# A change to a kernel

A Trainium2 kernel in Tile. Each change is traced through the code before it is run; then its result is given, and at the end why.

## The inputs

From the reference program:

~~~python
D_MODEL = 1024
BATCH = 1
SEQ = 1024
DEPTH = 1
HEAD_DIM = 64
ROPE_THETA = 10000.0
RMS_EPS = 1e-6
NEG_INF = -1e30
Q_BLOCK = 64
A_HEADS = 8
IDX_HEADS = 8
IDX_DIM = 32
DSA_TOPK_MAX = 256
B_HEADS = 8
B_KV_HEADS = 2
B_GROUP = B_HEADS // B_KV_HEADS
CMP_LEN = 32
CMP_STRIDE = 16
CMP_HIDDEN = 128
SLC_LEN = 64
SLC_TOPN = 16
WINDOW = 512
N_GROUPS = 4
EXPERTS_PER_GROUP = 8
N_EXPERTS = N_GROUPS * EXPERTS_PER_GROUP
TOP_K_INNER = 2
D_EXPERT = 256
MOE_BLOCK = 256
IN_SPLITS = (A_HEADS * HEAD_DIM, HEAD_DIM, HEAD_DIM, IDX_HEADS * IDX_DIM, IDX_DIM, IDX_HEADS,
             B_HEADS * HEAD_DIM, 6 * B_KV_HEADS * HEAD_DIM, 3 * B_HEADS, D_MODEL, D_MODEL)
IN_WIDTH = sum(IN_SPLITS)
SPLIT_POINTS = tuple(int(v) for v in np.cumsum(IN_SPLITS)[:-1])
kernel_name = "hybrid_dsa_nsa_hmoe_block"
_drawn_inputs = setup_inputs
def setup_inputs(seed: int = 0) -> dict:
    key = jax.random.key(seed)
    ks = jax.random.split(key, 24)
    def nrm(k, shape, scale):
        return jax.random.normal(k, shape, jnp.float32) * scale
    cmp_in = CMP_LEN * HEAD_DIM
    a_w = A_HEADS * HEAD_DIM
    b_w = B_HEADS * HEAD_DIM
    offs = jax.random.randint(ks[1], (BATCH, 1), 0, 1024, dtype=jnp.int32)
    return {
        "x": nrm(ks[0], (BATCH, SEQ, D_MODEL), 1.0),
        "positions": offs + jnp.arange(SEQ, dtype=jnp.int32)[None, :],
        "norm_mix": 1.0 + nrm(ks[2], (DEPTH, D_MODEL), 0.02),
        "w_in": nrm(ks[3], (DEPTH, D_MODEL, IN_WIDTH), D_MODEL ** -0.5),
        "pe_k": nrm(ks[4], (DEPTH, CMP_LEN, HEAD_DIM), 0.1),
        "w1_k": nrm(ks[5], (DEPTH, cmp_in, CMP_HIDDEN), cmp_in ** -0.5),
        "w2_k": nrm(ks[6], (DEPTH, CMP_HIDDEN, HEAD_DIM), CMP_HIDDEN ** -0.5),
        "pe_v": nrm(ks[7], (DEPTH, CMP_LEN, HEAD_DIM), 0.1),
        "w1_v": nrm(ks[8], (DEPTH, cmp_in, CMP_HIDDEN), cmp_in ** -0.5),
        "w2_v": nrm(ks[9], (DEPTH, CMP_HIDDEN, HEAD_DIM), CMP_HIDDEN ** -0.5),
        "w_br_a": nrm(ks[10], (DEPTH, a_w, D_MODEL), a_w ** -0.5),
        "w_br_b": nrm(ks[11], (DEPTH, b_w, D_MODEL), b_w ** -0.5),
        "w_out": nrm(ks[12], (DEPTH, D_MODEL, D_MODEL), D_MODEL ** -0.5),
        "norm_ffn": 1.0 + nrm(ks[13], (DEPTH, D_MODEL), 0.02),
        "w_group": nrm(ks[14], (DEPTH, D_MODEL, N_GROUPS), D_MODEL ** -0.5),
        "b_group": nrm(ks[15], (DEPTH, N_GROUPS), 0.01),
        "w_expert": nrm(ks[16], (DEPTH, D_MODEL, N_EXPERTS), D_MODEL ** -0.5),
        "b_expert": nrm(ks[17], (DEPTH, N_EXPERTS), 0.01),
        "w_gate_up": nrm(ks[18], (DEPTH, N_EXPERTS, D_MODEL, 2 * D_EXPERT), D_MODEL ** -0.5),
        "w_down": nrm(ks[19], (DEPTH, N_EXPERTS, D_EXPERT, D_MODEL), D_EXPERT ** -0.5),
        "norm_final": 1.0 + nrm(ks[20], (D_MODEL,), 0.02),
    }
def setup_inputs(seed=0):
    import zlib
    import numpy as np
    out = dict(_drawn_inputs(seed))
    spreads = {}
    factors = {'norm_mix': 3.276,
     'pe_k': 5.996,
     'b_group': 64.0,
     'b_expert': 21.233,
     'norm_final': 8.713,
     'pe_v': 5.172,
     'norm_ffn': 4.67}
    for name, (base, spread) in spreads.items():
        noise = np.random.default_rng([zlib.crc32(name.encode()), seed]).standard_normal(out[name].shape)
        drawn = base * np.exp(spread * noise) if base else spread * noise
        out[name] = jnp.asarray(drawn.astype(out[name].dtype))
    for name, factor in factors.items():
        out[name] = (out[name] * factor).astype(out[name].dtype)
    return out
~~~

## The kernel

This version passes the check below. Parts that the changes do not touch are left out, as marked.

~~~python
import math
from contextlib import ExitStack
import numpy as np
import concourse.bass as bass
import concourse.tile as tile
from concourse import mybir
from concourse.masks import make_identity
F32 = mybir.dt.float32
F32R = mybir.dt.float32r
BF = mybir.dt.bfloat16
I32 = mybir.dt.int32
U32 = mybir.dt.uint32
AF = mybir.ActivationFunctionType
OP = mybir.AluOpType
AX = mybir.AxisListType
PSUM = bass.MemoryType.PSUM
DRAM = bass.MemoryType.DRAM
P = 128
S = 1024
D = 1024
NT = S // P
KD = D // P
EPS = 1e-6
NEG = -1e30
NCAU = -2e38
SENT = -3e38
TOPK = 256
NCOUNT = 7
NCM = 7
NH, NH2 = 2, 2
NX, NXN = 4, 3
RATE = (1, 2)
# ... lines 33 to 41 stand in the diff
NL = 2
FMODE = "aaaaadad"
FSEQ = tuple(("ATCS".index(w[0]), int(w[1])) for w in "A0 A1 A2 T0 A3 C0 S0 T1 A4 A5 C1 S1 T2 A6 A7 C2 S2 T3 C3 S3".split())
PF = 3
LO = "dpppppp"
CP0 = 3
QND = range(8)
STO = 0
VAD = 1
FOLD = 1
NGT, NWR, NWH = 6, 2, 2
GE, WOC, WBE = "sp", 1, "sp"
DVN = (0, 1, 2)
HSP = 8
MST = 7
WHEN = (((1, 1, (0, 2)), (4, 2, (0, 1)), (5, 2, (0, 3)), (2, 1, (0, 7)), (3, 1, (1, 1)), (0, 0, (1, 5))),
        ((1, 1, (0, 2)), (4, 2, (0, 1)), (5, 2, (0, 3)), (2, 1, (0, 7)), (3, 1, (1, 1)), (0, 0, (1, 5)), (4, 1, (1, 7))))
END = ((2, 1), (5, 2), (3, 1), (4, 1), (5, 1))
NY = 2
NGH, NGL = 4, 3
NCL = 1
NCE = "pool"
GF = 4
ORDER = (2, 3, 7, 6, 5, 1, 4, 0)
HALVES = ((slice(0, 64), slice(64, 128)), (slice(64, 128), slice(0, 64)))
C_QA, C_KA, C_VA, C_QI, C_KI, C_WI = 0, 512, 576, 640, 896, 928
C_QB, C_KV, C_GB, C_GA, C_GTB, C_END = 936, 1448, 2216, 2240, 3264, 4288
TWO_PI_1, TWO_PI_2 = 6.25, 0.03125
_R = 2 * math.pi - 6.28125
TWO_PI_3 = float(np.float32(math.ldexp(round(math.ldexp(_R, 21)), -21)))
TWO_PI_4 = float(np.float32(_R - TWO_PI_3))
MAGIC = 1.5 * 2.0 ** 23
def tk_const():
    from statistics import NormalDist
    nd = NormalDist()
    o = np.zeros((P, 3, 6), np.float32)
    for t in range(2, NT):
        for p in range(P):
            n = t * P + p + 1
            z = nd.inv_cdf(1 - (TOPK - 4.5) / n)
            o[p, :, t - 2] = 1.0 / ((t + 1) * P), z, 1.0 / (n * nd.pdf(z))
    return o.reshape(P, 18)
def r32(ap):
    return ap.bitcast(F32R)
def f32(ap):
    return ap.bitcast(F32)
def emit(tc, A):
    nc = tc.nc
    es = ExitStack()
    pe, dve, act, pool, sp = nc.tensor, nc.vector, nc.scalar, nc.gpsimd, nc.sync
    def mkpool(stack, name, bufs=1, **kw):
        return stack.enter_context(tc.tile_pool(name=name, bufs=bufs, **kw))
    dram = mkpool(es, "dram", space=DRAM)
    cst = mkpool(es, "cst", side="left")
    def rsqrt(pl, out, v, w=1, bufs=2):
        i = pl.tile([P, w], I32, name="rsq_i", bufs=bufs)
        z = pl.tile([P, w], F32, name="rsq_z", bufs=bufs)
        u = pl.tile([P, w], F32, name="rsq_u", bufs=bufs)
        y = i.bitcast(F32)
        dve.tensor_scalar(i, v.bitcast(I32), 1, None, op0=OP.logical_shift_right)
        dve.tensor_scalar(i, i, -1.0, float(0x5F3759DF), op0=OP.mult, op1=OP.add)
        for it in range(2):
            if w == 1:
                dve.scalar_tensor_tensor(z, y, v, y, op0=OP.mult, op1=OP.mult)
            else:
                dve.tensor_tensor(z, y, y, op=OP.mult)
                dve.tensor_tensor(z, z, v, op=OP.mult)
            if it == 0:
                dve.tensor_scalar(u, z, 0.375, -1.25, op0=OP.mult, op1=OP.add)
                dve.tensor_tensor(u, u, z, op=OP.mult)
                dve.scalar_tensor_tensor(y, u, 1.875, y, op0=OP.add, op1=OP.mult)
            else:
                dve.tensor_scalar(u, z, -0.5, 1.5, op0=OP.mult, op1=OP.add)
                dve.tensor_tensor(out, u, y, op=OP.mult)
    st2 = cst.tile([P, 6], F32, name="st2")
    dve.memset(st2, 0.0)
    act.activation(st2, st2, AF.Square)
    ident = cst.tile([P, P], F32, name="ident")
    make_identity(nc, ident)
    identr = cst.tile([P, P], F32R, name="identr")
# ... lines 122 to 148 left out
    def load_chunk(cols, eng):
        W = sum(n for _, n in cols)
# ... lines 151 to 170 left out
    def prefetch(n=1):
        if not coming and chunks:
            coming.append(load_chunk(*chunks.pop(0)))
            coming.append(0)
            coming.append(None)
        while n and coming and coming[1] < KD // 2:
# ... lines 177 to 211 left out
    def rope(pl, out, src, t, H, half, eng=(nc.vector, nc.vector)):
# ... lines 213 to 216 left out
        a = pl.tile([P, H, 2, half], F32, name=f"ra{H}_{half}", bufs=1)
        b = pl.tile([P, H, 2, half], F32, name=f"rb{H}_{half}", bufs=1)
# ... lines 219 to 222 left out
    def list_part(pl, t, j, pos_, bufs=2):
# ... lines 224 to 247 left out
    with ExitStack() as pa:
# ... lines 249 to 252 left out
        def load_x(t):
            xt = xp.tile([P, D], F32, name="xt", bufs=NX)
            sp.dma_start(xt, A["x"][0, t * P:(t + 1) * P, :])
            xts.append(xt)
# ... lines 257 to 267 left out
            pps = ps1.tile([P, 512], F32, name="tr", bufs=2)
# ... lines 269 to 294 left out
        for g in ((0,), (1,), (2, 3), (4, 5), (6, 7)):
# ... lines 296 to 304 left out
            w_ = slice(g[0], g[-1] + 1)
            dve.tensor_scalar(rs[:, w_], ss[:, w_], 1.0 / D, EPS, op0=OP.mult, op1=OP.add)
            rsqrt(rt, rs[:, w_], rs[:, w_], len(g))
            for t in g:
# ... lines 309 to 313 left out
                tr = ps1.tile([P, 1024], F32, name="s2", bufs=2)
# ... lines 315 to 327 left out
                def post(t=t, kd=kd):
                    c = t * P
                    at = (slice(1 + c, 1 + c + P), slice(c, c + P))
                    tr = ps1.tile([P, 512], F32, name="tr", bufs=2)
                    for j in range(2):
                        pe.transpose(tr[:, j * P:(j + 1) * P], kd[:, j].rearrange("p a b -> p (a b)"), ident)
                    for h, (r, o) in enumerate(HALVES):
                        act.copy(T2[0][r, h, at[h]], tr[r, :P])
                        act.copy(T2[0][o, h, at[1 - h]], tr[r, :P])
                    for h, (r, o) in enumerate(HALVES):
                        dve.tensor_copy(T2[1][r, h, at[h]], tr[r, P:2 * P])
                        dve.tensor_copy(T2[1][o, h, at[1 - h]], tr[r, P:2 * P])
                late.append(post)
# ... lines 341 to 344 left out
    for j, nm in enumerate(("k", "v")):
        w1.append(w1p.tile([P, 16, P], F32, name=f"w1{nm}"))
# ... lines 347 to 350 left out
    for j, nm in enumerate(("k", "v")):
# ... lines 352 to 361 left out
        tr = ps1.tile([P, 512], F32, name="tr", bufs=2)
# ... lines 363 to 371 left out
        zb_ = ps1.tile([P, 512], F32, name="tr", bufs=2)
# ... lines 373 to 377 left out
        zp = ps1.tile([P, 512], F32, name="tr", bufs=2)
# ... lines 379 to 388 left out
        o2 = ps1.tile([P, 512], F32, name="tr", bufs=2)
# ... lines 390 to 401 left out
    with ExitStack() as pi:
# ... lines 403 to 409 left out
        def keys(g):
            ts_ = slice(g, g + G)
            src = kraw[:, ts_].rearrange("p t (a b) -> p t a b", a=2)
            out = ip.tile(tb, F32, name="qr")
# ... lines 414 to 424 left out
                tr = ps1.tile([P, 512], F32, name="tr", bufs=2)
# ... lines 426 to 430 left out
        for t in range(NT):
# ... lines 432 to 435 left out
            if t % G == G - 1:
                turns.append(keys(t - G + 1))
            if t == G + 1:
                late.append(turns[0])
            for j in range(2):
                if 0 <= t - CP0 - j < 2:
                    late.append(lambda t=t, j=j: (compress_pe, compress_bias)[t - CP0 - j](j))
        for j in range(2):
            late.append(lambda j=j: compress_in(j))
        late.append(turns[1])
        for j in range(2):
            late.append(lambda j=j: compress_out(j))
# ... lines 448 to 450 left out
    def index_units(ip):
        def split(t):
            r = []
            for g in range(2):
# ... lines 455 to 458 left out
                r.append(qs)
            return r
        def trans(qss):
            r = []
            for g, qs in enumerate(qss):
                qT = ip.tile([P, 4, P], F32R, name="qT", bufs=3)
                tr = ps1.tile([P, 512], F32, name="tr", bufs=2)
# ... lines 466 to 468 left out
                r.append(qT)
# ... lines 470 to 474 left out
        for t in range(2, NT):
# ... lines 476 to 478 left out
            for h in range(8):
                s2 = ps1.tile([P, 1024], F32, name="s2", bufs=2)
                for c in range(0, n, 512):
                    w_ = min(512, n - c)
                    pe.matmul(s2[:, c:c + w_], qT[h // 4][:, h % 4], kist[:, c:c + w_], start=True, stop=True)
# ... lines 484 to 506 left out
    with ExitStack() as pk:
# ... lines 508 to 511 left out
        def qstack(srcs, t, c):
            def post():
                n = len(srcs)
                tr = ps1.tile([P, 512], F32, name="tr", bufs=2)
                for j, (_, src) in enumerate(srcs):
# ... lines 517 to 520 left out
                for j, (br, _) in enumerate(srcs):
                    qTs = []
                    for x, (r, o) in enumerate(HALVES):
                        qTs.append(kq.tile([P, 2, P], F32R, name=f"qTs{x}"))
                        act.activation(qTs[x][r], trv[r, j], AF.Copy)
                    for x, (r, o) in enumerate(HALVES):
# ... lines 527 to 529 left out
            later[1].append(post)
        def kpost(kr, t):
            tr = ps1.tile([P, 512], F32, name="tr", bufs=2)
# ... lines 533 to 536 left out
            for x, (r, o) in enumerate(HALVES):
                act.activation(kB[x][r, :, 0, cs], trv[r], AF.Copy, scale=0.125)
            for x, (r, o) in enumerate(HALVES):
                dve.scalar_tensor_tensor(kB[x][r, :, 1, cs], trv[r], 0.125, f32(kB[x][r, :, 0, cs]), op0=OP.mult, op1=OP.subtract)
                (dve.tensor_copy, act.copy)[x](kB[x][o, :, :, cs], kB[x][r, :, :, cs])
        def kapost(ka, t):
            tr = ps1.tile([P, 512], F32, name="tr", bufs=2)
            pe.transpose(tr[:, :P], ka[:, t % 4 - 1:t % 4 + 1].rearrange("p a b -> p (a b)"), ident)
            cs = [slice((t - 1 + x) * P, (t + x) * P) for x in range(2)]
            for x, (r, o) in enumerate(HALVES):
                act.activation(kA[r, 0, cs[x]], tr[r, :P], AF.Copy, scale=0.125)
            for x, (r, o) in enumerate(HALVES):
                dve.scalar_tensor_tensor(kA[r, 1, cs[x]], tr[r, :P], 0.125, f32(kA[r, 0, cs[x]]), op0=OP.mult, op1=OP.subtract)
                (dve.tensor_copy, act.copy)[x](kA[o, :, cs[x]], kA[r, :, cs[x]])
        def roped(ps, t):
            qn = kq.tile([P, 4, 64], F32, name="qn", bufs=4)
            (dve.tensor_copy if t in QND else act.copy)(qn, ps[:, 0:256].rearrange("p (h d) -> p h d", h=4))
            qr = kq.tile([P, 4, 64], F32, name="qr", bufs=4)
            rope(kq, *(x.rearrange("p h (a b) -> p h a b", a=2) for x in (qr, qn)), t, 4, 32, (pool, pool, pool, pool))
            return qn, qr
        def step(t):
            for _ in range(RATE[t % 2]):
                next(units, None)
        for br, c0 in ((1, C_QB), (0, C_QA)):
            for c in range(2):
                hi, lo = next_chunk()
                for t in range(NT):
# ... lines 564 to 567 left out
                    qn, qr = roped(ps, t)
                    if STO:
                        step(t)
                    srcs = [(br, qr)]
                    if br:
                        srcs.append((2, qn))
                    qstack(srcs, t, c)
        for _ in units:
# ... lines 576 to 580 left out
        for t in range(NT):
            ps = project(t, hi, lo, 256)
            _, kr = roped(ps, t)
# ... lines 584 to 592 left out
            if t % 2:
                late.append(lambda ka=ka, t=t: kapost(ka, t))
            later[1].append(lambda kr=kr, t=t: kpost(kr, t))
        flush()
    with ExitStack() as pk:
# ... lines 598 to 601 left out
        with ExitStack() as pt:
# ... lines 603 to 605 left out
            mean, sd, th, lo_, hi_, cl, ch, cnt, t0, t1 = (sm(n) for n in
                ("mean", "sd", "th", "lo_", "hi_", "cl", "ch", "cnt", "t0", "t1"))
# ... lines 608 to 629 left out
            for it in range(NCOUNT):
# ... lines 631 to 643 left out
                if it == 0:
                    dve.tensor_scalar(t0, cnt, -mid, None, op0=OP.add)
                    dve.tensor_tensor(t1, sd, tkc[:, 2], op=OP.mult)
                    dve.tensor_tensor(t0, t0, t1, op=OP.mult)
# ... lines 648 to 650 left out
                else:
# ... lines 652 to 655 left out
                    dve.tensor_tensor(t1, hi_, lo_, op=OP.subtract)
                    dve.tensor_tensor(t1, t1, t0, op=OP.mult)
                    dve.tensor_tensor(th, lo_, t1, op=OP.add)
# ... lines 659 to 662 left out
            okp = ps1.tile([P, 512], F32, name="tr", bufs=2)
# ... lines 664 to 678 left out
                m8 = sm("m8", (P, 8), bufs=2)
                dve.max(m8, y[:, :n])
                t8 = sm("t8", (P, 8), bufs=2)
                dve.tensor_scalar(t8, i8, need[:, t - 2:t - 1], None, op0=OP.is_lt)
                dve.tensor_tensor(m8, m8, t8, op=OP.mult)
                dve.tensor_scalar(t8, t8, -1.0, -SENT, op0=OP.add, op1=OP.mult)
                dve.tensor_tensor(m8, m8, t8, op=OP.add)
                dve.match_replace(y[:, :n], m8, y[:, :n], SENT)
                dve.tensor_scalar(bias[:, soff[t]:soff[t] + n], y[:, :n], -2.5e38, NEG, op0=OP.is_gt, op1=OP.mult)
            fv = nc.values_load(flag[0:1, 0:1], engines=[mybir.EngineType.DVE], min_val=0, max_val=1)
            with tc.If(fv > 0):
                for t in range(2, NT):
                    n = (t + 1) * P
                    y = kt.tile([P, S], F32, name="y", bufs=2)
                    dve.tensor_copy(y[:, :n], sc[:, soff[t]:soff[t] + n])
                    for r in range(TOPK // 8):
                        m8 = sm("m8", (P, 8), bufs=2)
                        dve.max(m8, y[:, :n])
                        dve.match_replace(y[:, :n], m8, y[:, :n], SENT)
                    dve.tensor_scalar(bias[:, soff[t]:soff[t] + n], y[:, :n], -2.5e38, NEG, op0=OP.is_gt, op1=OP.mult)
        for c in range(8):
            hi, lo = next_chunk()
            for m in range(2):
                for n in range(2):
                    ps = ps1.tile([P, 512], F32, name="pj", bufs=2)
                    for k in range(KD):
                        mm3(ps, hi[:, k, m * P:(m + 1) * P], lo[:, k, m * P:(m + 1) * P],
                            hTh[:, k, n * 512:(n + 1) * 512], hTl[:, k, n * 512:(n + 1) * 512], k == 0, k == KD - 1)
                    prefetch()
                    gt = kq.tile([P, 512], F32, name="gt")
                    act.activation(gt, ps, AF.Sigmoid)
                    sp.dma_start(gscr[2 * c + m, :, n * 512:(n + 1) * 512], gt)
    pix.close()
    kp2 = mkpool(pm, "kp2", side="left", reuse_waits="tile")
    vB = kp2.tile([P, NT, 4, 64], F32, name="vB")
    hi, lo = next_chunk()
    for t in range(NT):
        ps = project(t, hi, lo, 256)
        pv = ps[:, :256].rearrange("p (h d) -> p h d", h=4)
        (act.copy if t % 2 else dve.tensor_copy)(vB[:, t], pv)
    flush()
    p1.close()
    pa2 = ExitStack()
    otp = mkpool(pa2, "otp", side="right", reuse_waits="tile")
    oT = [otp.tile([P, 4, S], F32, name=f"oT{b}") for b in range(2)]
    with ExitStack() as pa:
        ap_ = mkpool(pa, "ap", side="left", reuse_waits="tile")
        ps2 = mkpool(pa, "ps2", space=PSUM, reuse_waits="tile")
        cmask = ap_.tile([P, NT, 64], BF, name="cmask")
        dve.memset(cmask, 0.0)
        pool.affine_select(cmask, cmask, pattern=[[P, NT], [-16, 64]], compare_op=OP.is_ge, fill=NEG, base=-31,
                           channel_multiplier=1)
        causal = ap_.tile([P, S], BF, name="causal")
        dve.memset(causal, 0.0)
        dg = causal[:, S - P:]
        pool.affine_select(dg, dg, pattern=[[-1, P]], compare_op=OP.is_ge, fill=NEG, base=0, channel_multiplier=1)
        window = ap_.tile([P, 5 * P], BF, name="window")
        dve.tensor_copy(window, causal[:, S - 5 * P:])
        eg = window[:, :P]
        pool.affine_select(eg, eg, pattern=[[1, P]], compare_op=OP.is_gt, fill=NEG, base=0, channel_multiplier=-1)
        parts = ap_.tile([P, 2, P], BF, name="parts")
        dve.memset(parts, 1.0)
        pool.affine_select(parts[:, 0], parts[:, 0], pattern=[[1, P]], compare_op=OP.is_ge, fill=0.0, base=0, channel_multiplier=-1)
        pool.affine_select(parts[:, 1], parts[:, 1], pattern=[[-1, P]], compare_op=OP.is_gt, fill=0.0, base=0, channel_multiplier=1)
        vrow = ap_.tile([P, 1], F32, name="vrow")
        dve.memset(vrow, 1.0)
        pool.affine_select(vrow, vrow, pattern=[[0, 1]], compare_op=OP.is_ge, fill=0.0, base=-31, channel_multiplier=1)
        ev = [0]
        def evac(out, in_):
            ev[0] += 1
            if ev[0] % 2:
                act.activation(out, in_, AF.Copy)
            else:
                dve.tensor_copy(out, in_)
        CS = pool
        def flat(tr, n):
            ev[0] += 1
            h = ap_.tile([P, 512], F32, name="pth", bufs=NPT)
            return h[:n], (act.copy if EV[ev[0] % len(EV)] else dve.tensor_copy)(h[:n], tr[:n])
        def behind(i, j, sync=False):
# ... lines 759 to 769 stand in the diff
            q = ap_.tile([P, 8, P], F32R, name="q", bufs=4)
            pool.dma_start(q.rearrange("p a b -> p (a b)"), qscr[br, i])
            return q
        def stage(i, q, keys, j0, gate, masked, vidx, avf, first, last, win=False):
            n = (i - j0 + 1) * P
            fold = win and i >= 4 and FOLD
            n_ = n - P if fold else n
            pgs = {}
            st = {}
            def score(h):
                g, hh = divmod(h, 4)
                if hh == 0:
                    st[g] = (ap_.tile([P, 4], F32, name="nm", bufs=4), ap_.tile([P, 4], F32, name="sm_", bufs=4))
                nm, sm_ = st[g]
                kk = keys(h)
                cut = 384 if n == 640 else 512
                s2s = []
                for x in range(2):
                    if n_ > 512 or x == 0:
                        pg = ap_.tile([P, S], F32, name="pg", bufs=NPG)
                    if n > 512 or x == 0:
                        s2 = ps2.tile([P, 1024], F32, name="s2", bufs=2)
                    o_ = 512 * x if n <= 512 else 0
                    p0 = 512 * x if n_ <= 512 else 0
                    pgs[h + x] = pg[:, p0:p0 + n_]
                    s2s.append(s2[:, 512 - cut + o_:])
                cs = [(c, w_) for c, w_ in ((0, min(n, cut)), (cut, n - cut)) if w_ > 0]
                mm = None
                for x in range(2):
                    for c, w_ in cs:
                        mm_, mm = mm, pe.matmul(s2s[x][:, c:c + w_], q()[:, place(h + x)], kk[:, 0, j0 * P + c:j0 * P + c + w_], start=True, stop=False)
                        if mm_:
                            behind(mm, mm_)
                for c, w_ in cs:
                    for x in range(2):
                        r = slice(64 * x, 64 * x + 64)
                        mm_, mm = mm, pe.matmul(s2s[x][:, c:c + w_], q()[r, place(h + x)], kk[r, 1, j0 * P + c:j0 * P + c + w_], start=False, stop=True)
                        behind(mm, mm_)
                mask = bias[:, soff[i]:soff[i] + n] if masked else window if win and i >= 4 else causal[:, S - n:]
                if fold:
                    fr = ap_.tile([P, 2, P], F32, name="fr", bufs=1)
                    nf = ap_.tile([P, 2], F32, name="nf", bufs=2)
                    for x in range(2):
                        y = hh + x
                        dve.tensor_tensor_reduce(fr[:, x], s2s[x][:, :P], mask[:, :P], -1.0, 3e38, op0=OP.add, op1=OP.min, accum_out=nf[:, x:x + 1])
                        dve.tensor_tensor_reduce(pgs[h + x], s2s[x][:, P:n], mask[:, P:], -1.0, 3e38, op0=OP.add, op1=OP.min, accum_out=nm[:, y:y + 1])
                        dg = pgs[h + x][:, n_ - P:]
                        dve.tensor_tensor(dg, dg, fr[:, x], op=OP.min)
                    dve.tensor_tensor(nm[:, hh:hh + 2], nm[:, hh:hh + 2], nf, op=OP.min)
                for x in range(2):
                    pg, y = pgs[h + x], hh + x
                    if not fold:
                        dve.tensor_tensor_reduce(pg, s2s[x][:, :n], mask, -1.0, 3e38, op0=OP.add, op1=OP.min, accum_out=nm[:, y:y + 1])
                    act.activation(pg, pg, AF.Exp, bias=nm[:, y:y + 1], scale=-1.0, accum_out=sm_[:, y:y + 1])
                if h % NB == NB - 2:
                    hb = hh - NB + 2
                    dve.reciprocal(sm_[:, hb:hh + 2], sm_[:, hb:hh + 2])
                    for x in range(NB):
                        h_ = h - NB + 2 + x
                        g2 = 1.0 if gate is None else gat[:, i, gate * 8 + h_:gate * 8 + h_ + 1]
                        pool.tensor_scalar(pgs[h_], pgs[h_], sm_[:, hb + x:hb + x + 1], g2, op0=OP.mult, op1=OP.mult)
            def product(j):
                pts = []
                both = fold and j == i
                def transposes():
                    c = n_ - (i - j + 1) * P
                    for g in range(2):
                        tr = ps2.tile([P, 512], F32, name="tr", bufs=3)
                        for hh in range(4):
                            pe.transpose(tr[:, hh * P:(hh + 1) * P], pgs[4 * g + hh][:, c:c + P], ident)
                        if both:
                            for x in range(2):
                                h = ap_.tile([P, 512], F32, name="pth", bufs=NPT)
                                pts.append((h, dve.tensor_tensor(
                                    h.rearrange("p (a q) -> p a q", a=4), tr.rearrange("p (a q) -> p a q", a=4),
                                    parts[:, x:x + 1].to_broadcast([P, 4, P]), op=OP.mult)))
                        else:
                            pts.append(flat(tr, P))
                def matmuls():
                    if both:
                        av(avf(), lambda g: vidx(g, j0), pts[1::2], False, False)
# ... lines 851 to 857 stand in the diff
            r = {}
            def score():
                s2 = ps2.tile([P, 1024], F32, name="s2", bufs=2)
                sv = s2.rearrange("p (h x n) -> p h x n", h=8, x=2)
                for h in range(8):
                    pe.matmul(sv[:, h], q()[:, place(h)], kc[:, :, h // 4], start=h % 4 == 0, stop=False, skip_group_check=True)
                for g in range(0, 8, 4):
                    pe.matmul(sv[:, g:g + 4, 0], identb, cmask[:, i:i + 1, :].to_broadcast([P, 4, 64]),
                              start=False, stop=True, skip_group_check=True)
                pc = r["pc"] = ap_.tile([P, 8, 64], F32, name="pc", bufs=2)
                mx = ap_.tile([P, 8], F32, name="mx", bufs=2)
                act.activation(pc, sv[:, :, 1], AF.Copy)
                dve.tensor_tensor(pc, sv[:, :, 0], pc, op=OP.add)
                dve.tensor_reduce(mx, pc, axis=AX.X, op=OP.max)
                CS.tensor_tensor(pc, pc, mx[:, :, None].to_broadcast(bc), op=OP.subtract)
                act.activation(pc, pc, AF.Exp)
                dve.tensor_reduce(mx, pc, axis=AX.X, op=OP.add)
                dve.reciprocal(mx, mx)
                dve.tensor_tensor(mx, mx, gat[:, i, 0:8], op=OP.mult)
                if i == 0:
                    dve.tensor_scalar(mx, mx, vrow, None, op0=OP.mult)
                pool.tensor_tensor(pc, pc, mx[:, :, None].to_broadcast(bc), op=OP.mult)
            pts = []
            def transposes():
                for g in range(2):
                    tr = ps2.tile([P, 512], F32, name="tr", bufs=3)
                    for hh in range(4):
                        pe.transpose(tr[:64, hh * P:(hh + 1) * P], r["pc"][:, 4 * g + hh], ident)
# ... lines 886 to 892 stand in the diff
            def __call__(self):
                if self.v is None:
                    self.v = self.f()
                return self.v
        def out(b, i, avf):
            act.activation(oT[b][:, :, i * P:(i + 1) * P], avf().rearrange("p (h q) -> p h q", h=4), AF.Copy)
        stages = []
        for i in ORDER:
            qn, qr, qa = (once(lambda br=br, i=i: load_q(br, i)) for br in (2, 1, 0))
# ... lines 902 to 939 stand in the diff
    rp = mkpool(es, "rp", side="left")
    NE = 32
    iop = rp.tile([P, P], F32, name="iop")
    pool.iota(iop, pattern=[[1, P]], base=0, channel_multiplier=0, allow_small_or_imprecise_dtypes=True)
    ioe = iop[:, :NE]
    iog = rp.tile([P, NE], F32, name="iog")
    pool.iota(iog, pattern=[[1, 4], [0, 8]], base=0, channel_multiplier=0, allow_small_or_imprecise_dtypes=True)
    tid1 = rp.tile([P, NT], F32, name="tid1")
    pool.iota(tid1, pattern=[[P, NT]], base=1, channel_multiplier=1, allow_small_or_imprecise_dtypes=True)
    pad1 = rp.tile([P, 1], F32, name="pad1")
    pool.iota(pad1, pattern=[[0, 1]], base=S + 1, channel_multiplier=1, allow_small_or_imprecise_dtypes=True)
    onesb = rp.tile([P, P], BF, name="onesb")
    dve.memset(onesb, 1.0)
    before = rp.tile([P, P], BF, name="before")
    pool.affine_select(before, onesb, pattern=[[1, P]], compare_op=OP.is_gt, fill=0.0, base=0, channel_multiplier=-1)
    asg = rp.tile([P, NT, 2, NE], F32, name="asg")
    wgt = rp.tile([P, NT, 2], F32, name="wgt")
    posn = rp.tile([P, NT, 2], F32, name="posn")
    tsum = rp.tile([P, NE], BF, name="tsum")
    dve.memset(tsum, 0.0)
    pmg = ExitStack()
    ck = mkpool(es, "ck", bufs=16, side="left", reuse_waits="tile")
    mT = [[ck.tile([P, KD, P], F32R, name="ck") for x in "hl"] for t in range(NT)]
    psm = mkpool(pmg, "psm", space=PSUM, reuse_waits="tile")
    with ExitStack() as pw:
        wb = mkpool(pw, "wb", bufs=2, side="left", reuse_waits="tile")
        oTh = [wb.tile([P, 4, S], F32R, name=f"oTh{b}", bufs=1) for b in range(2)]
        oTl = [wb.tile([P, 4, S], F32R, name=f"oTl{b}", bufs=1) for b in range(2)]
        def load_br(c, bs=(0, 1)):
            r = []
            for b in bs:
                src = A["w_br_a" if b == 0 else "w_br_b"]
                wraw = wb.tile([P, 4, P], F32, name="wraw", bufs=NWR)
                for hf in range(2):
                    dict(sp=sp, act=act, pool=pool)[WBE].dma_start(wraw[64 * hf:64 * hf + 64], dtap(src, 256 * D * hf + P * c, [[D, 64], [64 * D, 4], [1, P]]))
                wh = wb.tile([P, 4, P], F32R, name=f"wh{b}", bufs=NWH)
                wl = wb.tile([P, 4, P], F32R, name=f"wl{b}", bufs=NWH)
                for i in (act.activation(wh, wraw, AF.Copy),
                          dve.tensor_tensor(wl, wraw, f32(wh), op=OP.subtract)):
                    if c == 0:
                        pin(i)
                r.append((wh, wl))
            return r
        whl = []
        pin = tc.keep_in_program_order
        for n in (1, 0):
            ns = slice(n * 512, (n + 1) * 512)
            for b in range(2):
                if n:
                    whl += load_br(0, (b,))
                for k in range(4):
                    pin(act.activation(oTh[b][:, k, ns], oT[b][:, k, ns], AF.Copy))
                    pin(dve.tensor_tensor(oTl[b][:, k, ns], oT[b][:, k, ns], f32(oTh[b][:, k, ns]), op=OP.subtract))
        pa2.close()
        wosp = mkpool(pmg, "wosp", bufs=1, side="right", reuse_waits="tile")
        wo1 = mkpool(pmg, "wo1", bufs=2, side="right", reuse_waits="tile")
        wos = []
        def split_places(pl):
            r = [[pl.tile([P, 512], F32R, name=f"wo{n}{k}{x}", bufs=1) for k in range(4) for x in "hl"] for n in range(2)]
            return [[r[n][2 * k:2 * k + 2] for n in range(2)] for k in range(4)]
        def load_wo(pl, whs):
            k = len(wos)
            wraw = wo1.tile([P, D], F32, name="h2T", bufs=NH) if k < 6 else pl.tile([P, D], F32, name="h2", bufs=NH2)
            pool.dma_start(wraw, A["w_out"][0, k * P:(k + 1) * P, :])
            wos.append(whs[k % 4])
            for n in range(2):
                wh, wl = whs[k % 4][n]
                r = wraw[:, n * 512:(n + 1) * 512]
                act.activation(wh, r, AF.Copy)
                dve.tensor_tensor(wl, r, f32(wh), op=OP.subtract)
        whs1 = split_places(wosp)
        for c in range(8):
            if WOC <= c <= WOC + 3:
                load_wo(wo1, whs1)
            if c:
                whl = load_br(c)
            for n in (1, 0):
                ns = slice(n * 512, (n + 1) * 512)
                ts = []
                for b in range(2):
                    wh, wl = whl[b]
                    gt = wb.tile([P, 512], F32, name="gt2", bufs=NGT)
                    dict(sp=sp, act=act, pool=pool)[GE].dma_start(gt, gscr[8 * b + c, :, ns])
                    ps = psm.tile([P, 512], F32, name="ps", bufs=3)
                    for k in range(4):
                        mm3(ps, wh[:, k, :], wl[:, k, :],
                            oTh[b][:, k, ns], oTl[b][:, k, ns], k == 0, k == 3)
                    dve.tensor_tensor(gt, ps, gt, op=OP.mult)
                    ts.append(gt)
# ... lines 1029 to 1047 left out
    def load_ahead(n, eng=sp):
        for _ in range(n):
            e, c = divmod(len(ahead), 6)
            if e < NE:
                pl, nm = rings[nchunk[0] % len(rings)]
                nchunk[0] += 1
                ahead.append(load_chunk_to(pl.tile([P, 2, 512], F32, name=nm), e, c, eng))
    with ExitStack() as pw:
        wo = mkpool(pw, "wo", bufs=2, side="right", reuse_waits="tile")
        whs2 = split_places(wo)
        while len(wos) < KD:
# ... lines 1059 to 1073 left out
        def square(t, xt, n):
            if n == 0:
                S1[t] = wo.tile([P, 2], F32, name="s1")
                H2[t] = wo.tile([P, D], F32, name="h2", bufs=NH2)
            ns = slice(n * 512, (n + 1) * 512)
            act.activation(H2[t][:, ns], xt[:, ns], AF.Square, accum_out=S1[t][:, n:n + 1])
        def normed(t, xt):
# ... lines 1081 to 1083 left out
            h2, s1 = H2[t], S1[t]
            dve.tensor_tensor(s1[:, 0:1], s1[:, 0:1], s1[:, 1:2], op=OP.add)
            dve.tensor_scalar(s1[:, 0:1], s1[:, 0:1], 1.0 / D, EPS, op0=OP.mult, op1=OP.add)
            r1 = R1[t] = wo.tile([P, 1], F32, name="r1")
            rsqrt(wo, r1, s1[:, 0:1])
# ... lines 1089 to 1099 left out
            tr = psm.tile([P, 512], F32, name="tr", bufs=2)
# ... lines 1101 to 1112 left out
        def router(t):
# ... lines 1114 to 1138 left out
            ng = wo.tile([P, 2], F32, name="ng")
            dve.tensor_scalar(ng[:, 0:1], m8[:, 0:1], -1.0, None, op0=OP.mult)
            dve.tensor_scalar(ng[:, 1:2], v8[:, 0:1], -1.0, None, op0=OP.mult)
            eg = wo.tile([P, 4], F32, name="eg")
            gs = wo.tile([P, 2], F32, name="gs")
            act.activation(eg, lg[:, 0:4], AF.Exp, bias=ng[:, 0:1], accum_out=gs[:, 0:1])
            d2 = wo.tile([P, 2], F32, name="d2")
            act.activation(d2, v8[:, 0:2], AF.Exp, bias=ng[:, 1:2], accum_out=gs[:, 1:2])
# ... lines 1147 to 1150 left out
        def places(t, tt):
# ... lines 1152 to 1156 left out
            for j in range(2):
# ... lines 1158 to 1160 left out
                r.append(list_part(wo, t, j, posn[:, t, j:j + 1]))
# ... lines 1162 to 1165 left out
        X2, XT, LS, TT, RR, S1, R1, H2 = ({} for _ in range(8))
# ... lines 1167 to 1178 left out
        for t in range(NT):
# ... lines 1180 to 1185 left out
            for n in range(2):
                ps = psm.tile([P, 512], F32, name="ps", bufs=3)
                ns = slice(n * 512, (n + 1) * 512)
# ... lines 1189 to 1193 left out
                dve.tensor_tensor(xt[:, ns], ps, xt[:, ns], op=OP.add)
# ... lines 1195 to 1214 left out
    with ExitStack() as pf:
# ... lines 1216 to 1221 left out
        for i in range(NXG):
            xg = ft.tile([P, D], F32, name=f"xg{i}", bufs=1)
            pool.memset(xg, 0.0)
            xgs.append(xg)
# ... lines 1226 to 1233 left out
                tr = psf.tile([P, 512], F32, name="tr", bufs=2)
# ... lines 1235 to 1259 left out
            tr = psf.tile([P, 512], F32, name="at", bufs=2)
# ... lines 1261 to 1265 left out
        def down(aT, dn, w):
            y = ft.tile([P, D], F32, name="y", bufs=NY)
            for n in range(2):
                yp = psf.tile([P, 512], F32, name="yp", bufs=2)
                ns = slice(n * 512, (n + 1) * 512)
                for k in range(2):
                    pe.matmul(yp, aT[:, k], dn[k][:, n], start=k == 0, stop=k == 1)
                if n:
                    act.activation(y[:, ns], yp, AF.Copy, scale=w)
                else:
                    dve.tensor_scalar(y[:, ns], yp, w, None, op0=OP.mult)
# ... lines 1277 to 1281 left out
        def rounds():
# ... lines 1283 to 1287 left out
            with tc.For_i(0, nr, 1):
# ... lines 1289 to 1303 left out
                with tc.For_i(0, NE, 1) as e:
                    W = []
                    for c in range(6):
                        w = load_chunk_to(ft.tile([P, 2, 512], F32, name="y", bufs=NY), e, c)
                        W.append(split(w) if c < 4 else w)
# ... lines 1309 to 1323 left out
        def load_acc():
            xts = [big("x") for _ in range(NT)]
# ... lines 1326 to 1328 left out
        def final(xts, add=None):
# ... lines 1330 to 1341 left out
            def root(b):
                s1 = s1s[b]
                q = r1s[b] = ft.tile([P, 2], F32, name="rs_q", bufs=4)
                pin(dve.tensor_scalar(s1, s1, 1.0 / D, EPS, op0=OP.mult, op1=OP.add))
                pin(act.activation(q, s1, AF.Sqrt))
            def factors(b):
                s1, q = s1s[b], r1s[b]
# ... lines 1349 to 1351 left out
                pin(dve.tensor_tensor(z, z, s1, op=OP.mult))
# ... lines 1353 to 1367 left out
        def keep():
            e, _, dn = late_[1]
            w = lwt[:, col[e]]
            yh, yl = kept[e] = big("yh", F32R), big("yl", F32R)
            for n in range(2):
                yp = psf.tile([P, 512], F32, name="yp", bufs=2)
                ns = slice(n * 512, (n + 1) * 512)
                for k in range(2):
                    pe.matmul(yp, late_[2][:, k], dn[k][:, n], start=k == 0, stop=k == 1)
                act.activation(yh[:, ns], yp, AF.Copy, scale=w)
                dve.scalar_tensor_tensor(yl[:, ns], yp, w, f32(yh[:, ns]), op0=OP.mult, op1=OP.subtract)
        def finish():
# ... lines 1380 to 1384 left out
            def add(t, xt):
                for n in range(2):
                    ns = slice(n * 512, (n + 1) * 512)
                    ps = psf.tile([P, 512], F32, name=("u", "tr")[n], bufs=2)
                    ys = [(sels[e], y) for e, yy in kept.items() for y in yy]
                    for k, (sel, y) in enumerate(ys):
                        pe.matmul(ps, sel[:, t * P:(t + 1) * P], y[:, ns], start=k == 0, stop=k == len(ys) - 1)
                    tc.keep_in_program_order(dve.tensor_tensor(xt[:, ns], ps, xt[:, ns], op=OP.add))
# ... lines 1393 to 1406 left out
        def down_late():
            if late_[1]:
                e, _, dn = late_[1]
# ... lines 1410 to 1429 left out
        for e in range(NE):
            load_ahead(6)
            if e == NE - GF:
                gfin = big("gfin")
                row = io_s = big("iota")
                pool.memset(row, 0.0)
                sp.dma_start(row[0:1, :], dtap(A["norm_final"], 0, [[0, 1], [1, D]]))
                for n in range(2):
                    gp = psf.tile([P, 512], F32, name="at", bufs=2)
                    ns = slice(n * 512, (n + 1) * 512)
                    pe.matmul(gp, ident[:, 0:1].to_broadcast([P, P]), row[:, ns], start=True, stop=True)
                    act.copy(gfin[:, ns], gp)
# ... lines 1442 to 1447 left out
            sg = up(late_[0], [halves.pop((e, c)) for c in range(4)], lambda c: between(e, c))
# ... lines 1449 to 1467 left out
~~~

## The check

Each version is built for the chip and then run in the instruction-level simulator with its race detector on. The run must end, and the outputs must be finite and agree with the reference within bounds. A version can fail by a data race, a semaphore race, a deadlock, NaN or inf, wrong values, a read of memory that it has not written, or a refusal by the build. The simulator fills memory that was never written with NaN and refuses most reads of bytes that still belong to an earlier tile. Tile gives a tile its slot at its first write; tiles of one tag take their slots in the order in which the code first writes them, while other ready work may be reordered; a deadlock over slots is found when the kernel is built.

## Change 1, to the kernel above

~~~diff
--- before.py
+++ after.py
@@ -33,9 +33,8 @@
 RK = 69
 MSE = None
 EV = (1, 0)
-HELD = 0
 NPG = 18
-NPT = 4
+NPT = 5
 NB = 4
 NCR = 10
 NXG = 3
@@ -759,11 +758,15 @@
             cl = mybir.DependencyClass
             tc.add_manual_dep(i.ins, j.ins.name, mybir.DependencyInfo(cl.Sync if sync else cl.NoSync, mybir.DependencyReason.DATA),
                               reason="side by side")
+        row = []
         def av(av, v, pts, first, last):
             a = pe.matmul(av[:64, :], v(0), pts[0][0], start=first, stop=last)
-            behind(a, pts[1][1], True)
+            for j, sync in row:
+                if j is not pts[0][1]:
+                    behind(a, j, sync)
             b = pe.matmul(av[64:, :], v(1), pts[1][0], start=first, stop=last)
             behind(b, a)
+            row[:] = [(b, False)]
         def place(h):
             return h // 4 * 4 + h % 2 * 2 + h % 4 // 2
         def load_q(br, i):
@@ -851,7 +854,7 @@
                         av(avf(), lambda g: vidx(g, j), pts[::2], False, last)
                     else:
                         av(avf(), lambda g: vidx(g, j), pts, first and j == j0, last and j == i)
-                return transposes, matmuls
+                return transposes, matmuls, pts
             return ([lambda h=h: score(h) for h in range(0, 8, 2)], [product(j) for j in range(j0 + (1 if fold else 0), i + 1)])
         def cmp_stage(i, q, avf):
             bc = [P, 8, 64]
@@ -886,7 +889,7 @@
                     pts.append(flat(tr, 64))
             def matmuls():
                 av(avf(), lambda g: vc[:, g], pts, True, False)
-            return [score], [(transposes, matmuls)]
+            return [score], [(transposes, matmuls, pts)]
         class once:
             def __init__(self, f):
                 self.f, self.v = f, None
@@ -902,38 +905,39 @@
             avB, avA = (once(lambda: ps2.tile([P, 512], F32, name="av", bufs=1)) for _ in range(2))
             s1, t1 = cmp_stage(i, qn, avB)
             s2_, t2 = stage(i, qr, lambda h: kB[h // 4][:, 0], 0, 1, False, lambda g, j: vB[:, j, g, :], avB, False, False)
-            stages.append(((qn, qr), s1 + s2_, t1 + t2, None))
+            stages.append(((qn, qr), s1 + s2_, t1 + t2, None, 0))
             s3, t3 = stage(i, qr, lambda h: kB[h // 4][:, 1], max(0, i - 4), 2, False, lambda g, j: vB[:, j, 2 + g, :], avB,
                            False, True, win=True)
-            stages.append(((), s3, t3, lambda i=i, a=avB: out(1, i, a)))
+            stages.append(((), s3, t3, lambda i=i, a=avB: out(1, i, a), int(i >= 4 and FOLD)))
             s4, t4 = stage(i, qa, lambda h: kA, 0, None, i >= 2, lambda g, j: vA[:, j, :], avA, True, True)
-            stages.append(((qa,), s4, t4, lambda i=i, a=avA: out(0, i, a)))
-        prev, fin = [], None
-        stages.append(((), [], [], None))
-        held = []
-        def unhold(n):
-            while len(held) > n:
-                held.pop(0)()
-        for x, (_, su, tu, f) in enumerate(stages):
+            stages.append(((qa,), s4, t4, lambda i=i, a=avA: out(0, i, a), 0))
+        prev, fin, wide = [], None, 0
+        stages.append(((), [], [], None, 0))
+        for x, (_, su, tu, f, w_) in enumerate(stages):
             for nx in stages[x:x + 2]:
                 for q in nx[0]:
                     q()
-            ns, nt = len(su), len(prev)
-            m = max(ns, nt)
+            n_ = len(prev) - wide
+            groups = [prev[:n_][k:k + 2] for k in range(0, n_, 2)] + [prev[n_:]] * wide
+            ns, ng = len(su), len(groups)
+            m = max(ns, ng)
             a = b = 0
             for k in range(m):
-                if (k + 1) * nt // m > b:
-                    prev[b][0]()
-                    held.append(prev[b][1])
+                group = []
+                if (k + 1) * ng // m > b:
+                    group = groups[b]
                     b += 1
+                for u in group:
+                    u[0]()
                 while a < (k + 1) * ns // m:
                     su[a]()
                     a += 1
-                unhold(HELD)
+                row[:] = [(p[1], True) for u in group for p in u[2]]
+                for u in group:
+                    u[1]()
             if fin:
-                held.append(fin)
-            prev, fin = tu, f
-        unhold(0)
+                fin()
+            prev, fin, wide = tu, f, w_
     pm.close()
     acc = dram.tile([S, D], F32, name="acc")
     h2s = dram.tile([S, D], F32, name="h2s")
~~~

### Trace

1. The diff, hunk by hunk.
 - `HELD = 0` goes, and `NPT` rises from 4 to 5. Tag `pth` in pool `ap` gets a fifth slot of 512 fp32, 2 KiB per partition.
 - `row = []` appears. `av` takes its ordering edges from `row` instead of the single edge `behind(a, pts[1][1], True)`, then stores `(b, False)`.
 - `product` and `cmp_stage` return `pts` as a third tuple member.
 - Stages get a fifth member: 1 for a window stage with `i >= 4`, else 0.
 - The driving loop issues units in pairs: transposes of the group, score pieces, then matmuls of the group. `held` and `unhold` go. The buffers touched are `tr` (PSUM, 3), `pth` (5), `av` (PSUM, 1), and the timing of `pg`, `s2` and `pc`.

2. Grouping arithmetic. At x=0 `prev` is empty and `wide` is 0, so `n_ = 0`, `groups = []` and ng = 0. `su` for i=2 is 1+4 = 5 pieces, so m = 5 and `(k + 1) * 0 // 5 > 0` never holds. At x=1 `prev` holds 1 cmp unit and 3 products, which makes groups of 2 and 2. With ns = 4 and ng = 2, b moves at k=1 and k=3. For i=7 the first stage gives 1+8 = 9 units, so groups of 2, 2, 2, 2, 1 and m = 5, one per trip. The final empty stage has ns = 0 and m = ng, so each trip takes one group. b rises by at most one per k because m >= ng, and it ends at ng. No unit is lost or repeated.

3. The wide unit. For a window stage with i=7, j0 = 3 and fold holds, so products run over `range(4, 8)`, four units. `n_ = 4 - 1 = 3` gives [4,5], [6] and the wide [7]. Only `j == i` sets `both`, and that is the last unit. The flag `int(i >= 4 and FOLD)` matches `fold = win and i >= 4 and FOLD`. It travels by `prev, fin, wide = tu, f, w_`, so it describes `prev` and not the current stage.

4. Do the `pth` slots suffice? An ordinary unit writes two tiles (one per g), so a pair holds 4. The wide unit writes 2 x 2 = 4 and stands alone. All are written before the group's first matmul, and 4 <= 5. The next group's first tile takes slot 5. Its second waits for a tile of the group before, read by a matmul that stands earlier in the code. A pair containing the wide unit would need 6, but step 3 excludes it.

5. Could the three `tr` banks lock against this? A pair writes four `tr` tiles. The fourth transpose waits for the first evacuation, which needs only its own `pth` slot, already available by step 4. Every wait points to an instruction earlier in program order, so the earliest unfinished instruction can always go. PSUM remains `s2` 2 x 2 banks, `tr` 3 and `av` 1, eight in all.

6. The new edges. `row[:] = [(p[1], True) for u in group for p in u[2]]` is evaluated after `u[0]()`, and `pts` is the same list object the transposes append to, so it is filled. The first `av` puts `a` behind every evacuation of the group except `pts[0][1]`. Does dropping that one leave a read unordered? `a` takes `pts[0][0]` as an operand, so the dependency tracking covers it; `b` likewise reads `pts[1][0]`. The removed explicit edge on `pts[1][1]` was only extra ordering for `a`; `b`'s own read carries its wait. The evacuations all precede `a` in the code, so no edge points forward.

7. Second `av` in a group: `row` is `[(b, False)]`, a NoSync edge between two TensorE instructions. That gives queue order, and matmuls start and complete in program order by the Trainium skill's TensorE page. Unit 2's `a` still waits on its own `pts[0]` as an operand. In the wide unit the first call passes `pts[1::2]`; element 0 is then original `pts[1]`, an instruction in `row`, skipped and covered by the operand. The second call passes `pts[::2]`, again covered by operands.

8. Are the objects in `p[1]` legal for `.ins`? Formerly only `pts[1][1]` was used. Now `pts[0][1]` of a second unit is used as well. It is the return of `dve.tensor_copy`, or of `dve.tensor_tensor` in the wide unit. The old wide unit already used a `tensor_tensor` return. For `tensor_copy`, the EV alternation put it always at index 0, so it is newly used; vector calls elsewhere return instructions passed to `pin`. It closes by likeness of the API, with small doubt.

9. Accumulation. `av` bufs=1. The order stays cmp (`start` True), sel, win (`stop` True), then `out`. `fin` runs after all groups of `prev`, and `avA` is first written in the next pass, after `out(1, ...)`. With HELD at 0, the old `unhold` already ran at once, so the sequence of accumulations is the same. `av[:64]` and `av[64:]` lie in different quadrants, so one start flag does not clear the other's bits.

10. A new neighbourhood: the cmp unit's K=64 matmuls now precede a K=128 product's matmuls into the same bank. Could two row tiles collide? The PSUM page warns about different row tiles writing one bank x quadrant. Here the cmp operand `h[:64]` starts at row 0, and the next spans rows 0-127, so it includes the same rows and columns and cannot run beside the earlier `a`. The intervening `b` writes the other quadrants. No disjoint row tile appears.

11. `pg` and others. A stage writes at most 8 `pg` tiles while the previous 8 live, 16 <= 18, even if all transposes of `prev` come last. `pc`: the cmp unit is in the first group of the next pass, and bufs 2 covers it. `q` loading is unchanged. Transposes of a pair read `pgs` scored and scaled in the earlier pass.

12. Names. `row` is later rebound by `row = io_s = big("iota")` in `emit`, after the last `av` call. `n_` and `w_` inside `stage` are its own locals. The lambdas bind `i` and `a` by default. `HELD` has no printed use left.

13. Space, bytes per partition. `ap`: masks and `vrow` 1024+2048+1280+512+32, `pth` 10240, `q` 16384, `pg` 73728, `fr` 1024, `pc` 4096, small ones 384, together 110752. `oT` 32768, `vB` 8192. Inferred from indexing: `kA` 8192, `kB` 32768, `bias` 8448, `vA` 2048, gates 768, identities 1280, `kc` and `vc` about 1536. The sum is about 206752 against roughly 212992 usable. The rest of `cst` is left out, so some 6 KiB stands against unseen constants. The total cannot be closed; the growth is 2048.

14. Weighing. Slot counts, edges, accumulation order and grouping all close. The riskiest new access is the write of the fourth `pth` tile before any matmul of its group, closed by `NPT = 5` and by `[prev[n_:]] * wide` keeping the wide unit alone. The remaining risk is a refusal for space in SBUF. The forecast is a pass.

Verdict before the run: it passes the check (chance of passing: 87 in 100).

### Result

The version passed the check. It also gave the right result on a Trainium2 chip.

## Why change 1 passed

A near version deadlocked:

~~~text
DeadlockException: Deadlock detected!
Tile pth_7133 (needed by I-7134, InstTensorTensor from kernel.py::846) is waiting for a slot of tag 'pth' (without tag= or offset=, a tile's tag is its name) of pool 'ap' (bufs=4); all of that tag's slots are held by pth_7110, pth_7117, pth_7124, pth_7126.
Tile q_7995 (needed by I-7996, InstDMACopy from kernel.py::774) is waiting for a slot of tag 'q' (without tag= or offset=, a tile's tag is its name) of pool 'ap' (bufs=4); all of that tag's slots are held by q_7014, q_7395, q_7628, q_7630.
[cut]
~~~

From that version to this one:

~~~diff
--- before.py
+++ after.py
@@ -35,5 +35,5 @@
 EV = (1, 0)
 NPG = 18
-NPT = 4
+NPT = 5
 NB = 4
 NCR = 10
@@ -906,17 +906,18 @@
             s1, t1 = cmp_stage(i, qn, avB)
             s2_, t2 = stage(i, qr, lambda h: kB[h // 4][:, 0], 0, 1, False, lambda g, j: vB[:, j, g, :], avB, False, False)
-            stages.append(((qn, qr), s1 + s2_, t1 + t2, None))
+            stages.append(((qn, qr), s1 + s2_, t1 + t2, None, 0))
             s3, t3 = stage(i, qr, lambda h: kB[h // 4][:, 1], max(0, i - 4), 2, False, lambda g, j: vB[:, j, 2 + g, :], avB,
                            False, True, win=True)
-            stages.append(((), s3, t3, lambda i=i, a=avB: out(1, i, a)))
+            stages.append(((), s3, t3, lambda i=i, a=avB: out(1, i, a), int(i >= 4 and FOLD)))
             s4, t4 = stage(i, qa, lambda h: kA, 0, None, i >= 2, lambda g, j: vA[:, j, :], avA, True, True)
-            stages.append(((qa,), s4, t4, lambda i=i, a=avA: out(0, i, a)))
-        prev, fin = [], None
-        stages.append(((), [], [], None))
-        for x, (_, su, tu, f) in enumerate(stages):
+            stages.append(((qa,), s4, t4, lambda i=i, a=avA: out(0, i, a), 0))
+        prev, fin, wide = [], None, 0
+        stages.append(((), [], [], None, 0))
+        for x, (_, su, tu, f, w_) in enumerate(stages):
             for nx in stages[x:x + 2]:
                 for q in nx[0]:
                     q()
-            groups = [prev[k:k + 2] for k in range(0, len(prev), 2)]
+            n_ = len(prev) - wide
+            groups = [prev[:n_][k:k + 2] for k in range(0, n_, 2)] + [prev[n_:]] * wide
             ns, ng = len(su), len(groups)
             m = max(ns, ng)
@@ -937,5 +938,5 @@
             if fin:
                 fin()
-            prev, fin = tu, f
+            prev, fin, wide = tu, f, w_
     pm.close()
     acc = dram.tile([S, D], F32, name="acc")
~~~

The danger is a group that needs more `pth` tiles than there are slots before any of its matmuls is issued. The loop now runs every `u[0]()` of a group before any `u[1]()`. An ordinary unit writes two `pth` tiles and the wide one (`both`) writes four.

`groups = [prev[:n_][k:k + 2] for k in range(0, n_, 2)] + [prev[n_:]] * wide` leaves the wide unit alone, so no group needs more than four of the five slots. `int(i >= 4 and FOLD)` and `prev, fin, wide = tu, f, w_` carry the flag with its units.

The near version cut `prev` blindly into pairs. A window stage with `i >= 4` has four units, so its last pair joined an ordinary unit with the wide one: six tiles. The message fits this. pth_7110 and pth_7117 are likely the ordinary unit's, and pth_7124 and pth_7126 the wide unit's at g=0. pth_7133, for I-7134 (InstTensorTensor), is the fifth. The matmuls that would free a slot come later in the code, and by `row` the first of them waits for every evacuation of the group, I-7134 included. `NPT = 5` alone would still be one short of six (not run). The counts come from the code. The rule that first writes of a tag follow code order is Tile's, and the message shows the wait.

The trace in hindsight. The forecast was right. Steps 3 and 4 decided it: the wide unit stands alone, and "A pair containing the wide unit would need 6", which is the near version's deadlock. Step 14 is false where it says the fourth `pth` write is "closed by `NPT = 5`": four tiles fit four slots already, so the fifth slot is margin by this count, and the separate group is what closes it (`NPT = 4` with this grouping: not run). Step 9 is loose where it says the old `unhold` "already ran at once": `held.append(fin)` left `fin` until the first `unhold(HELD)` of the next pass, after that trip's transposes and score pieces, and the new loop calls `fin()` straight away; its conclusion stands, because `out` precedes the next pass's matmuls in both. The other numbers recount correctly, including 110752 and 206752 bytes. Step 8 rested on likeness of the API, step 10 on a guess about overlapping row tiles, and step 13 on left-out lines. The build settles 8 and 13. For step 10, the right result on the chip shows no harm in that run.

To carry over. When a change issues the transposes of several units before any of their matmuls, add up the tiles of each tag that every possible group writes before its first releasing read. Use the largest unit, here the folded diagonal with four `pth` tiles, and check that its flag travels with the units it describes.
